# A change to a kernel

A Trainium2 kernel in raw Bass. Each change is traced through the code before it is run; then its result is given, and at the end why.

## The inputs

From the reference program:

~~~python
D_MODEL = 1024
BATCH = 1
SEQ = 256
DEPTH = 2
GRID_W = 64
CTX_LEN = 256
HEAD_DIM = 64
ATTN_DIM = D_MODEL // 2
N_Q_HEADS = ATTN_DIM // HEAD_DIM
N_KV_HEADS = N_Q_HEADS // 4
Q_PER_KV = N_Q_HEADS // N_KV_HEADS
KV_DIM = N_KV_HEADS * HEAD_DIM
GMLP_DIM = D_MODEL - ATTN_DIM
GMLP_GROUP_DIM = 128
N_GMLP_GROUPS = GMLP_DIM // GMLP_GROUP_DIM
CHUNK = 128
MIX_DIM = ATTN_DIM + GMLP_DIM
IN_DIM = ATTN_DIM + 2 * KV_DIM + 2 * GMLP_DIM
FF_DIM = 4 * D_MODEL
Q_BLOCK = 128
ROPE_THETA = 10000.0
EPS = 1e-6
N_MOD = 6
N_DIFF_HEADS = 4
DIFF_V_DIM = 2 * HEAD_DIM
DIFF_QK = N_DIFF_HEADS * 2 * HEAD_DIM
DIFF_WIDTH = N_DIFF_HEADS * DIFF_V_DIM
N_FOX_HEADS = 8
FOX_WIDTH = N_FOX_HEADS * HEAD_DIM
N_BUCKETS = 32
MAX_DISTANCE = 128
N_KEYS = 128
N_EXPERTS = N_KEYS * N_KEYS
PEER_HEADS = 8
PEER_TOPK = 16
PEER_QDIM = 256
PEER_HALF = PEER_QDIM // 2
TOKEN_BLOCK = 128
IN_SIZES = (DIFF_QK, DIFF_QK, DIFF_WIDTH, FOX_WIDTH, FOX_WIDTH, FOX_WIDTH, N_FOX_HEADS, D_MODEL, D_MODEL)
def setup_inputs(seed=0):
    out = dict(first_inputs(seed))
    for name, value in second_inputs(seed + 1).items():
        if name != "x":
            out[name + "_2"] = value
    return out
def setup_inputs(seed=0):
    import zlib
    import numpy as np
    out = dict(_drawn_inputs(seed))
    spreads = {}
    factors = {'norm1_g': 4.072,
     'q_norm_g': 8.0,
     'k_norm_g': 8.0,
     'gmlp_norm_g': 6.82,
     'b_spatial': 6.988,
     'norm2_g': 2.834,
     'norm1_g_2': 7.261,
     'b_forget_2': 8.0,
     'diff_lambda_2': 8.0,
     'diff_subln_g_2': 52.488,
     'norm2_g_2': 59.383,
     'final_norm_g_2': 8.412}
    for name, (base, spread) in spreads.items():
        noise = np.random.default_rng([zlib.crc32(name.encode()), seed]).standard_normal(out[name].shape)
        drawn = base * np.exp(spread * noise) if base else spread * noise
        out[name] = __import__('jax').numpy.asarray(drawn.astype(out[name].dtype))
    for name, factor in factors.items():
        out[name] = (out[name] * factor).astype(out[name].dtype)
    return out
~~~

## The kernel

This version passes the check below. Parts that the changes do not touch are left out, as marked.

~~~python
import math
from contextlib import ExitStack
import numpy as np
import concourse.bass as bass
from concourse import mybir
F32 = mybir.dt.float32
U32 = mybir.dt.uint32
ALU = mybir.AluOpType
ACT = mybir.ActivationFunctionType
AX = mybir.AxisListType
P = 128
D = 1024
KD = D // P
LAYERS = 2
LAT = 2
TILES = 4
SEQ = LAT * P
HD = 64
AH, AKV = 8, 2
QW, KVW, GW = 512, 128, 512
ZW = QW + 2 * KVW
FF = 4 * D
EPS = 1e-6
CH = 512
SLOTS = 4
SCALE = HD ** -0.5
DH, FH = 4, 8
W2IN = 5128
FFCOL = 3072
PH, TOPK, NK = 8, 16, 128
NE = NK * NK
CONSTS = 13
CHUNKS_A, CHUNKS_B = 68, 18
PICKS = PH * TOPK
ROWS = 16
HALF = ROWS // 2
NEG = -1.0e30
REL = 384
def t5_bucket(dist, buckets=32, far=128):
    n = np.maximum(dist, 0)
    exact = buckets // 2
    nf = np.maximum(n, 1).astype(np.float32)
    large = exact + (np.log(nf / np.float32(exact)) / np.float32(math.log(far / exact))
                     * np.float32(buckets - exact)).astype(np.int32)
    return np.where(n < exact, n, np.minimum(large, buckets - 1))
# ... lines 46 to 55 left out
    onehot = np.zeros((33, REL), np.float32)
    onehot[t5_bucket(dist), np.arange(REL)] = dist >= 0
    onehot[32] = np.where(dist >= 0, 0.0, NEG)
# ... lines 59 to 61 left out
    pickv = np.zeros((2, 2, P), np.float32)
    pickv[np.arange(2), np.arange(2)] = 1.0
# ... lines 64 to 70 left out
def build(nc, A, out):
    ctx = ExitStack()
    with ctx:
        ctx.enter_context(nc.allow_non_contiguous_dma("small strided loads"))
        def sb(name, shape, dt=F32):
            return ctx.enter_context(nc.sbuf_tensor(name, shape, dt))
        def sem(name):
            return ctx.enter_context(nc.semaphore(name))
        def spread(ap, axis, n):
            ap = ap.unsqueeze(axis)
            shape = list(ap.shape)
            shape[axis] = n
            return ap.broadcast_to(shape)
        ring = sb("ring", [P, SLOTS, KD * CH])
        x = sb("x", [P, TILES, D])
        hT = sb("hT", [P, KD, TILES * P])
        big = sb("big", [P, 16384])
        gate = sb("gate", [P, 2, 2, D])
        xn = sb("xn", [P, 2, D])
        kT = sb("kT", [P, 2, TILES * P])
        wide = sb("wide", [P, D])
        ggain = sb("ggain", [P, GW])
        wsp = sb("wsp", [P, 4, P])
        wsT = sb("wsT", [P, 4, P])
        eye = sb("eye", [P, P])
        rows = sb("rows", [72, P])
        cols = sb("cols", [P, 72])
        cond = sb("cond", [P, 16])
        pickv = sb("pickv", [2, 2, P])
        rope = sb("rope", [P, LAT, 2, HD])
        modcol = sb("modcol", [P, 4, KD, 2])
        modA = sb("modA", [P, 2, KD, 2])
# ... lines 103 to 113 left out
        rel = sb("rel", [33, DH])
# ... lines 115 to 119 left out
        pick_now = sb("pick_now", [P, 2, HALF], U32)
        bias_rows = nc.dram_tensor("bias_rows", [DH, P, REL], F32).ap()
        h1T = big[:, :].rearrange("p (b t) -> p b t", t=TILES * P)
        modrow = big[0:2, 0:6 * D]
        bmod = big[0:2, 6 * D:12 * D]
        z = big[:, 0:3072].rearrange("p (t n) -> p t n", t=TILES)
        ug = big[:, 3072:7168].rearrange("p (a t n) -> p a t n", a=2, t=TILES)
        gm = big[:, 7168:9216].rearrange("p (t n) -> p t n", t=TILES)
# ... lines 128 to 131 left out
        tB = big[:, 14976:15616]
        qn = big[:, 15616:16384]
        gq = wide[:, 0:640]
        onehot = kT[0:33, 0, 0:REL]
        brow = kT[0:DH, 1, 0:REL]
        dfT = big[:, 0:4096].rearrange("p (a b t) -> p a b t", a=4, b=4)
        dfv = big[:, 4096:6144].rearrange("p (a t n) -> p a t n", a=2, t=LAT)
        sig = big[:, 6144:10240].rearrange("p (a b t) -> p a b t", a=2, b=KD)
# ... lines 140 to 174 left out
        bank = [ctx.enter_context(nc.psum_tensor(f"bank{i}", [P, 512], F32)) for i in range(8)]
        FIRST = ["col", "rel", "mod", "modT", "gate", "xTv", "xTs", "z", "ws", "qkT", "sp", "s",
                 "pT", "o", "mT", "y", "f1", "f2"]
        SECOND = {"BxTv": 4, "BxTs": 4, "proj": 36, "ff": 1, "sk": 1, "Bs": 32, "BpT": 24, "Bo": 4,
                  "yT": 4, "mg": 8, "By": 4, "q2": 16, "sc": 8, "acc": 2}
        filled = {f: sem("filled_" + f) for f in FIRST + list(SECOND)}
        emptied = {f: sem("emptied_" + f) for f in FIRST + list(SECOND)}
        landed = [sem(f"chunk_landed{i}") for i in range(SLOTS)]
        chunk_used = sem("chunk_used")
        consts_in, x_in, bmod_in, wide_in = sem("consts_in"), sem("x_in"), sem("bmod_in"), sem("wide_in")
        bias_out, bias_in, final_in = sem("bias_out"), sem("bias_in"), sem("final_in")
        modA_ready = sem("modA_ready")
        xn_ready, qn_ready, vn_ready = sem("xn_ready"), sem("qn_ready"), sem("vn_ready")
        nm_ready, pv_done, mix_ready = sem("nm_ready"), sem("pv_done"), sem("mix_ready")
        layer_done = sem("layer_done")
        result_ready, out_done = sem("result_ready"), sem("out_done")
        row_in = [sem(f"row_in{i}") for i in range(ROWS)]
        VROWS = [j for j in range(ROWS) if j % 4 == 3]
        PROWS = [j for j in range(ROWS) if j % 4 != 3]
        NV, NP, RUN = len(VROWS), len(PROWS), PICKS // ROWS
        PER = {"Bxn": 4, "ff_z": 1, "ff_e": 1, "c_ready": 1, "p_ready": 32, "w_ready": 8,
# ... lines 196 to 200 left out
        S = {f: sem(f) for f in PER}
# ... lines 202 to 204 left out
        class Side:
            def __init__(self):
                self.layer, self.n, self.held = None, {}, [None] * 8
            def at(self, n, name):
                return n if self.layer is None else self.layer * PER[name] + n
            def next(self, fam):
                self.n[fam] = self.n.get(fam, 0) + 1
                return self.at(self.n[fam], fam)
            def freed(self, b):
                if self.held[b] is None:
                    return (consts_in, 16 * CONSTS) if self.layer is None else (layer_done, self.layer + 1)
                old, n = self.held[b]
                return emptied[old], self.at(n, old)
            def claim(self, fam, b):
                self.n[fam] = self.n.get(fam, 0) + 1
                self.held[b] = (fam, self.n[fam])
                return bank[b]
            def new_layer(self, layer):
                self.layer, self.n, self.held = layer, {}, [None] * 8
        GROUPS, n = [], 0
        for kind, heads, maps in ((0, DH, 2), (1, FH, 1)):
# ... lines 226 to 228 left out
                    n += maps
        GROUP_OF = [g for g, (kind, *_) in enumerate(GROUPS) for _ in range(2 - kind)]
        LAST_GROUP = [3, 7, 15, 23]
        @block.sync
        def _(sp):
            count = 0
            def put(src, slot):
                k, w = src.shape[1], src.shape[2]
                dst = ring[:, slot, 0:k * w].rearrange("p (k n) -> p k n", k=k)
                sp.dma_start(dst, src).then_inc(landed[slot], 16)
            def chunk(src):
                nonlocal count
                if count >= SLOTS:
                    sp.wait_ge(chunk_used, count - SLOTS + 1)
                put(src, count % SLOTS)
                count += 1
            for layer in range(LAYERS):
                w = A["w_mod"][layer].rearrange("(k p) n -> p k n", p=P)
                for c in range(12):
                    chunk(w[:, :, c * CH:(c + 1) * CH])
                w = A["w_in"][layer].rearrange("(k p) n -> p k n", p=P)
                for a, b in ((0, 512), (512, 768), (768, 1280), (1280, 1792)):
                    chunk(w[:, :, a:b])
                w = A["w_out"][layer].rearrange("(k p) n -> p k n", p=P)
                for c in range(2):
                    chunk(w[:, :, c * CH:(c + 1) * CH])
                w = A["w_ff1"][layer].rearrange("(k p) n -> p k n", p=P)
                for c in range(8):
                    chunk(w[:, :, c * CH:(c + 1) * CH])
                w = A["w_ff2"][layer].rearrange("(c k p) n -> c p k n", p=P, k=KD)
                for h in range(2):
                    for c in range(4):
                        chunk(w[c, :, :, h * CH:(h + 1) * CH])
            assert count == CHUNKS_A
            with sp.Fori(0, LAYERS) as l:
                c = 0
                def chunk_of_layer(src):
                    nonlocal c
                    sp.wait_ge(chunk_used, l * CHUNKS_B + CHUNKS_A + max(0, c - SLOTS + 1))
                    sp.nop(nofuse=True)
                    put(src, c % SLOTS)
                    c += 1
                def of_layer(name):
                    w = A[name].rearrange("l (k p) n -> l p k n", p=P)
                    return w[bass.ds(l, 1)].rearrange("l p k n -> (l p) k n")
                w = of_layer("w_in_2")
                for a in (0, 512, 1024, 1536, 2048, 2560, 3080, 3592, 4104, 4616):
                    chunk_of_layer(w[:, :, a:a + CH])
                chunk_of_layer(of_layer("w_diff_o_2"))
                chunk_of_layer(of_layer("w_fox_o_2"))
                for name, m in (("w_out_2", 2), ("w_query_2", 4)):
                    w = of_layer(name)
                    for i in range(m):
                        chunk_of_layer(w[:, :, i * CH:(i + 1) * CH])
                assert c == CHUNKS_B
            sp.wait_ge(result_ready, 1)
            sp.dma_start(out.rearrange("o (t p) n -> (o p) t n", p=P), xn[:, :, :]).then_inc(out_done, 16)
            sp.wait_ge(out_done, 16)
        @block.gpsimd
        def _(pool):
            me = Side()
            def load(dst, src, s):
                pool.dma_start(dst, src).then_inc(s, 16)
            load(eye[:, :], A["eye"], consts_in)
            load(rows[0:8, :], A["c"].rearrange("a (k p) -> (a k) p", p=P), consts_in)
            load(rows[8:16, :], A["c_ctx"].rearrange("(k p) -> k p", p=P), consts_in)
            for i, name in enumerate(("norm1_g", "norm2_g", "norm1_g_2")):
                load(rows[16 + 16 * i:32 + 16 * i, :], A[name].rearrange("l (k p) -> (l k) p", p=P), consts_in)
            load(rows[64:72, :], A["b_spatial"].rearrange("l g p -> (l g) p"), consts_in)
            load(onehot, A["onehot"], consts_in)
            load(rel[0:32, :], A["rel_bias_2"], consts_in)
            load(rel[32:33, :], A["ones4"], consts_in)
            load(pickv[:, :, :], A["pickv"].rearrange("a (b p) -> a b p", b=2), consts_in)
            load(rope[:, :, :, :], A["rope"].rearrange("(t p) (a n) -> p t a n", p=P, a=2), consts_in)
            load(iota[:, :], A["iota16"].broadcast_to([P, 16]), consts_in)
            load(x[:, 0:2, :], A["x"].rearrange("o (t p) n -> (o p) t n", p=P), x_in)
            load(x[:, 2:4, :], A["ctx"].rearrange("o (t p) n -> (o p) t n", p=P), x_in)
            for layer in range(LAYERS):
                if layer:
                    pool.wait_ge(filled["f2"], 2 * TILES)
                load(bmod, A["b_mod"][layer:layer + 1, :].broadcast_to([2, 6 * D]), bmod_in)
                for a in range(AH + AKV):
                    g = A["q_norm_g" if a < AH else "k_norm_g"][layer:layer + 1]
                    load(gq[:, a * HD:(a + 1) * HD], g.broadcast_to([P, HD]), wide_in)
                load(ggain[:, :], A["gmlp_norm_g"][layer:layer + 1].broadcast_to([P, GW]), wide_in)
                load(wsp[:, :, :], A["w_spatial"][layer].rearrange("g p q -> p g q"), wide_in)
                if layer == 0:
                    pool.wait_ge(emptied["rel"], 1)
                    load(bias_rows, spread(brow, 1, P), bias_out)
            pool.wait_ge(bias_out, 16)
            pool.wait_ge(layer_done, 1)
            load(bias, bass.AP(tensor=bias_rows.tensor, offset=P - 1, ap=[[REL - 1, P], [P * REL, DH], [1, SEQ]]), bias_in)
            load(mask, A["mask"], bias_in)
# ... lines 322 to 326 left out
                def of_layer(name):
                    return A[name][bass.ds(l, 1)]
# ... lines 329 to 372 left out
        def _(pe):
            me = Side()
            chunks = 0
            def next_chunk():
                nonlocal chunks
                slot, n = chunks % SLOTS, chunks // SLOTS + 1
                if me.layer is None:
                    pe.wait_ge(landed[slot], 16 * n)
                else:
                    before = len(range(slot, CHUNKS_A, SLOTS))
                    pe.wait_ge(landed[slot], me.at(16 * (n + before), f"landed{slot}"))
                chunks += 1
                return slot
            def fill(fam, ins):
                ins.then_inc(filled[fam], 1)
            read = 0
            def used(m=1):
                nonlocal read
                read += m
            def tell(ins):
                nonlocal read
                if read:
                    ins.then_inc(chunk_used, read)
                    read = 0
            def norm_T(fams, source, ready, tiles, name=None, first=0):
                for t in range(tiles):
                    pe.wait_ge(ready, me.at(first + t + 1, name))
                    for half, fam in enumerate(fams):
                        pe.wait_ge(*me.freed((2 * t + half) % 8))
                        o = me.claim(fam, (2 * t + half) % 8)
                        for b in range(4):
                            k = 4 * half + b
                            last = nc.tensor.transpose(o[:, b * P:(b + 1) * P], source(t)[:, k * P:(k + 1) * P], eye[:, :])
                            if b == 0:
                                tell(last)
                        fill(fam, last)
            def product(o, lhs, rhs):
                n = len(lhs)
                last = None
                for k in range(n):
                    last = nc.tensor.matmul(o, lhs[k], rhs[k], start=k == 0, stop=k == n - 1)
                    if k == 0 and n == KD:
                        tell(last)
                return last
            pe.wait_ge(consts_in, 16 * CONSTS)
            pe.wait_ge(*me.freed(0))
            fill("col", nc.tensor.transpose(me.claim("col", 0)[:, 0:72], rows[:, :], eye[0:72, 0:72]))
            pe.wait_ge(*me.freed(1))
            fill("rel", nc.tensor.matmul(me.claim("rel", 1)[0:DH, 0:REL], rel[:, :], onehot, start=True, stop=True))
            pe.wait_ge(emptied["col"], me.at(1, "col"))
            units, tiles_before = 0, 0
            for layer in range(LAYERS):
                NT = TILES if layer == 0 else LAT
                for c in range(12):
                    slot = next_chunk()
                    pe.wait_ge(*me.freed(c % 8))
                    o = me.claim("mod", c % 8)
                    last = product(o[0:2, :], [cond[:, k::KD] for k in range(KD)],
                                   [ring[:, slot, k * CH:(k + 1) * CH] for k in range(KD)])
                    fill("mod", last)
                    used()
                pe.wait_ge(emptied["mod"], me.at(me.n["mod"], "mod"))
                pe.wait_ge(*me.freed(4))
                o = me.claim("modT", 4)
                for i, kind in enumerate((0, 1, 3, 4)):
                    for k in range(KD):
                        at = (i * KD + k) * 2
                        last = nc.tensor.transpose(o[:, at:at + 2], modrow[:, kind * D + k * P:kind * D + (k + 1) * P],
                                                   eye[0:2, 0:2])
                        if at == 0:
                            tell(last)
                fill("modT", last)
                b = 5
                for g, kind in enumerate((2, 5)):
                    for v in range(2 if layer == 0 else 1):
                        for half in range(2):
                            pe.wait_ge(*me.freed(b % 8))
                            o = me.claim("gate", b % 8)
                            at = kind * D + half * CH
                            fill("gate", nc.tensor.matmul(o[:, :], pickv[:, v, :], modrow[:, at:at + CH],
                                                          start=True, stop=True))
                            b += 1
                norm_T(("xTv", "xTs"), lambda t: xn[:, t % 2, :], xn_ready, TILES, first=tiles_before)
# ... lines 456 to 459 left out
                for c in range(4):
                    slot, w = next_chunk(), (512, 256, 512, 512)[c]
                    for t in range(TILES if c == 1 else NT):
                        pe.wait_ge(*me.freed(b % 8))
                        o = me.claim("z", b % 8)
                        last = product(o[:, 0:w], [hT[:, k, t * P:(t + 1) * P] for k in range(KD)],
# ... lines 466 to 500 left out
                N = NT * AH
# ... lines 502 to 541 left out
                for half in range(2):
                    slot = next_chunk()
                    for t in range(NT):
                        pe.wait_ge(*me.freed((half * NT + t) % 8))
                        o = me.claim("y", (half * NT + t) % 8)
                        last = product(o[:, :], [hT[:, k, t * P:(t + 1) * P] for k in range(KD)],
# ... lines 548 to 554 left out
                for c in range(8):
                    slot = next_chunk()
                    for i in range(4):
                        pe.wait_ge(*me.freed((c * 4 + i) % 8))
                        o = me.claim("f1", (c * 4 + i) % 8)
                        last = product(o[:, 0:NT * P],
                                       [ring[:, slot, k * CH + i * P:k * CH + (i + 1) * P] for k in range(KD)],
                                       [hT[:, k, 0:NT * P] for k in range(KD)])
                        fill("f1", last)
                    used()
                for half in range(2):
                    outs = []
                    for t in range(NT):
                        pe.wait_ge(*me.freed(half * NT + t))
                        outs.append(me.claim("f2", half * NT + t))
                    for c in range(4):
                        slot = next_chunk()
                        if half == 0:
                            pe.wait_ge(emptied["f1"], me.at(me.n["f1"] - 32 + 8 * (c + 1), "f1"))
                        for t in range(NT):
                            for k in range(KD):
# ... lines 576 to 580 left out
                            if c == 3:
                                fill("f2", last)
                        used()
            tell(pe.drain())
            with pe.Fori(0, LAYERS) as l:
                me.new_layer(l)
                chunks = 0
# ... lines 588 to 591 left out
                b = 4
                def columns(fam, slot, block, w=CH):
                    nonlocal b
                    pe.wait_ge(*me.freed(b % 8))
                    o = me.claim(fam, b % 8)
                    last = product(o[:, 0:SEQ], [ring[:, slot, k * w + block * P:k * w + (block + 1) * P] for k in range(KD)],
                                   [h2[:, k, :] for k in range(KD)])
                    fill(fam, last)
                    b += 1
                    return last
# ... lines 602 to 749 left out
        def _(act):
            me = Side()
            def free(fam, ins):
                ins.then_inc(emptied[fam], 1)
            act.wait_ge(filled["col"], me.next("col"))
            nc.scalar.activation(cols[:, :], bank[0][:, 0:72], ACT.Copy)
            free("col", nc.scalar.activation(cond[:, :], bank[0][:, 0:16], ACT.Silu))
            act.wait_ge(filled["rel"], me.next("rel"))
            free("rel", nc.scalar.activation(brow, bank[1][0:DH, 0:REL], ACT.Copy))
            units = 0
            for layer in range(LAYERS):
                NT = TILES if layer == 0 else LAT
                b = 5
                for g in range(2):
                    for v in range(2 if layer == 0 else 1):
                        for half in range(2):
                            act.wait_ge(filled["gate"], me.next("gate"))
                            free("gate", nc.scalar.activation(gate[:, g, v, half * CH:(half + 1) * CH],
                                                              bank[b % 8][:, :], ACT.Copy))
                            b += 1
                def norm_evac(which, tiles):
                    act.wait_ge(modA_ready, layer + 1)
                    for t in range(tiles):
                        act.wait_ge(filled["xTs"], me.next("xTs"))
                        for i in range(4):
                            k = 4 + i
                            last = nc.scalar.activation(hT[:, k, t * P:(t + 1) * P],
                                                        bank[(2 * t + 1) % 8][:, i * P:(i + 1) * P], ACT.Identity,
                                                        bias=modcol[:, 2 * which, k, t // 2:t // 2 + 1],
                                                        scale=modA[:, which, k, t // 2:t // 2 + 1])
                        free("xTs", last)
                norm_evac(0, TILES)
                b = 0
                for c in range(4):
                    for t in range(TILES if c == 1 else NT):
# ... lines 785 to 793 left out
                act.wait_ge(filled["ws"], me.next("ws"))
                free("ws", nc.scalar.activation(wsT[:, :, :].rearrange("p g n -> p (g n)"), bank[b % 8][:, :], ACT.Copy))
                b += 1
                if layer == 0:
                    act.wait_ge(bias_out, 16)
                for t in range(TILES):
                    if t < NT:
                        act.wait_ge(filled["qkT"], me.next("qkT"))
# ... lines 802 to 809 left out
                N = NT * AH
# ... lines 811 to 924 left out
        def _(dve):
            me = Side()
            v = nc.vector
            def flush():
                return dve.drain()
            def free(fam, ins):
                ins.then_inc(emptied[fam], 1)
            def rstd(o, i, n):
                w = i.shape[1]
                m, y, a, b = (nw[:, k, 0:w] for k in range(4))
                v.tensor_scalar(m, i, 1.0 / n, EPS, ALU.mult, ALU.add)
                flush()
                v.tensor_single_scalar(a.bitcast(U32), m.bitcast(U32), 1, ALU.logical_shift_right)
                flush()
                v.tensor_scalar(y.bitcast(U32), a.bitcast(U32), -1.0, float(0x5F3759DF), ALU.mult, ALU.add)
                flush()
                for step in range(3):
                    v.tensor_tensor(a, y, y, ALU.mult)
                    flush()
                    v.scalar_tensor_tensor(b, a, -0.5, m, ALU.mult, ALU.mult)
                    flush()
                    v.scalar_tensor_tensor(y if step < 2 else o, b, 1.5, y, ALU.add, ALU.mult)
                    flush()
            def row_stats(tiles):
                for t in range(tiles):
                    v.tensor_tensor_reduce(out=xn[:, t % 2, :], in0=x[:, t, :], in1=x[:, t, :], scale=1.0,
                                           scalar=0.0, op0=ALU.mult, op1=ALU.add, accum_out=ss[:, t:t + 1])
                    if t % 2:
                        flush()
                rstd(rst[:, 0:tiles], ss[:, 0:tiles], D)
            def row_norm(t, o):
                return v.tensor_scalar(o, x[:, t, :], rst[:, t:t + 1], None, ALU.mult)
            dve.wait_ge(emptied["col"], me.at(1, "col"))
            dve.wait_ge(x_in, 32)
            v.memset(st[:, :], 1.0)
            flush()
            transposed, units = 0, 0
            for layer in range(LAYERS):
                NT = TILES if layer == 0 else LAT
                dve.wait_ge(bmod_in, 16 * (layer + 1))
                for c in range(12):
                    dve.wait_ge(filled["mod"], me.next("mod"))
                    at = slice(c * CH, (c + 1) * CH)
                    free("mod", v.tensor_tensor(modrow[:, at], bank[c % 8][0:2, :], bmod[:, at], ALU.add))
                dve.wait_ge(filled["modT"], me.next("modT"))
                free("modT", v.tensor_copy(modcol[:, :, :, :].rearrange("p a k v -> p (a k v)"), bank[4][:, 0:64]))
                flush()
                for which in range(2):
                    g = cols[:, 16 + 16 * which + 8 * layer:24 + 16 * which + 8 * layer]
                    v.scalar_tensor_tensor(modA[:, which, :, :], modcol[:, 2 * which + 1, :, :], 1.0,
                                           spread(g, 2, 2), ALU.add, ALU.mult)
                flush().then_inc(modA_ready, 1)
                def norm(which, tiles):
                    nonlocal transposed
                    if transposed:
                        dve.wait_ge(filled["xTs"], transposed)
                    row_stats(tiles)
                    for t in range(tiles + 1):
                        if t < tiles:
                            if transposed + t - 2 >= 0:
                                dve.wait_ge(filled["xTs"], transposed + t - 1)
                            row_norm(t, xn[:, t % 2, :]).then_inc(xn_ready, 1)
                        if t >= 1:
                            dve.wait_ge(filled["xTv"], me.next("xTv"))
                            u = t - 1
                            for i in range(4):
                                last = v.tensor_scalar(hT[:, i, u * P:(u + 1) * P], bank[2 * u % 8][:, i * P:(i + 1) * P],
                                                       modA[:, which, i, u // 2:u // 2 + 1],
                                                       modcol[:, 2 * which, i, u // 2:u // 2 + 1], ALU.mult, ALU.add)
                            free("xTv", last)
                    transposed += tiles
# ... lines 996 to 998 left out
                def heads(ap, t):
                    return ap[:, (0 if t < NT else AH) * HD:(AH + AKV) * HD].rearrange("p (h n) -> p h n", n=HD)
                def head_stats(t):
                    return st[:, t * 10 + (0 if t < NT else AH):t * 10 + 10]
# ... lines 1003 to 1071 left out
                N = NT * AH
                def attn_out(t):
                    w = rs[:, t * AH:(t + 1) * AH]
                    dve.wait_ge(pv_done, units + (t + 1) * AH)
                    v.reciprocal(rr[:, :], w)
                    flush()
                    free("o", v.tensor_tensor(z[:, t, 0:512].rearrange("p (h n) -> p h n", n=HD),
                                              bank[6 + t % 2][:, :].rearrange("p (h n) -> p h n", n=HD),
                                              spread(rr[:, :], 2, HD), ALU.mult))
                    flush().then_inc(mix_ready, 1)
# ... lines 1082 to 1093 left out
                def gated(fam, which, at, banks):
                    for half in range(2):
                        for t in range(NT):
                            dve.wait_ge(filled[fam], me.next(fam))
                            cut = slice(half * CH, (half + 1) * CH)
                            tmp = xn[:, t % 2, 0:CH]
                            free(fam, v.tensor_tensor(tmp, bank[banks(half, t)][:, :], gate[:, which, t // 2, cut], ALU.mult))
                            flush()
                            v.tensor_tensor(x[:, t, cut], x[:, t, cut], tmp, ALU.add)
                            flush()
                gated("y", 0, 0, lambda half, t: (half * NT + t) % 8)
                norm(1, NT)
                for c in range(32):
                    dve.wait_ge(filled["f1"], me.next("f1"))
                    s = bank[c % 8][:, 0:NT * P]
                    v.tensor_scalar(xn[:, c % 2, 0:NT * P], s, 0.0, None, ALU.max)
                    flush()
                    free("f1", v.tensor_tensor(h1T[:, c, 0:NT * P], s, xn[:, c % 2, 0:NT * P], ALU.mult))
                gated("f2", 1, 0, lambda half, t: half * NT + t)
            v.memset(layerE[:, :], 0.0)
            flush().then_inc(layer_done, 1)
            dve.wait_ge(bias_in, 32)
            with dve.Fori(0, LAYERS) as l:
# ... lines 1117 to 1120 left out
                for t in range(LAT):
                    row_norm(t, xn[:, t, :]).then_inc(S["Bxn"], 1)
                for t in range(LAT):
                    dve.wait_ge(filled["BxTv"], me.next("BxTv"))
# ... lines 1125 to 1338 left out
def used():
    raise NotImplementedError
_INS = ["x", "c", "ctx", "c_ctx", "w_mod", "b_mod", "norm1_g", "w_in", "q_norm_g", "k_norm_g",
# ... lines 1342 to 1345 left out
def kernel(**inputs):
# ... lines 1347 to 1351 left out
    for name, a in {**named, **constants()}.items():
        arrays[f"in_{name}"] = a
        views[name] = nc.dram_tensor(f"in_{name}", a.shape, mybir.dt.from_np(a.dtype), kind="ExternalInput").ap()
    out = nc.dram_tensor("out_x", (1, SEQ, D), F32, kind="ExternalOutput").ap()
# ... lines 1356 to 1359 left out
~~~

## The check

Each version is built for the chip and then run in the instruction-level simulator with its race detector on. The run must end, and the outputs must be finite and agree with the reference within bounds. A version can fail by a data race, a semaphore race, a deadlock, NaN or inf, wrong values, a read of memory that it has not written, or a refusal by the build. The simulator fills memory that was never written with NaN and refuses most reads of bytes that still belong to an earlier tile.

## Change 1, to the kernel above

~~~diff
--- before.py
+++ after.py
@@ -29,7 +29,7 @@
 FFCOL = 3072
 PH, TOPK, NK = 8, 16, 128
 NE = NK * NK
-CONSTS = 13
+VECTORS, CONSTS = 7, 9
 CHUNKS_A, CHUNKS_B = 68, 18
 PICKS = PH * TOPK
 ROWS = 16
@@ -95,8 +95,8 @@
         eye = sb("eye", [P, P])
         rows = sb("rows", [72, P])
         cols = sb("cols", [P, 72])
-        cond = sb("cond", [P, 16])
-        pickv = sb("pickv", [2, 2, P])
+        cond = sb("cond", [P, KD, 32])
+        pickv = sb("pickv", [P, 2, P])
         rope = sb("rope", [P, LAT, 2, HD])
         modcol = sb("modcol", [P, 4, KD, 2])
         modA = sb("modA", [P, 2, KD, 2])
@@ -120,8 +120,9 @@
         pick_now = sb("pick_now", [P, 2, HALF], U32)
         bias_rows = nc.dram_tensor("bias_rows", [DH, P, REL], F32).ap()
         h1T = big[:, :].rearrange("p (b t) -> p b t", t=TILES * P)
-        modrow = big[0:2, 0:6 * D]
-        bmod = big[0:2, 6 * D:12 * D]
+        modrow = [kT[:, 0, :], kT[:, 1, :], wsT[:, :, :].rearrange("p g n -> p (g n)")]
+        bmod = [wide[:, 0:CH], wide[:, CH:2 * CH], ggain[:, :]]
+        modt = xn[:, :, CH:2 * CH]
         z = big[:, 0:3072].rearrange("p (t n) -> p t n", t=TILES)
         ug = big[:, 3072:7168].rearrange("p (a t n) -> p a t n", a=2, t=TILES)
         gm = big[:, 7168:9216].rearrange("p (t n) -> p t n", t=TILES)
@@ -132,8 +133,8 @@
         tB = big[:, 14976:15616]
         qn = big[:, 15616:16384]
         gq = wide[:, 0:640]
-        onehot = kT[0:33, 0, 0:REL]
-        brow = kT[0:DH, 1, 0:REL]
+        onehot = hT[0:33, 4, 0:REL]
+        brow = hT[0:DH, 5, 0:REL]
         dfT = big[:, 0:4096].rearrange("p (a b t) -> p a b t", a=4, b=4)
         dfv = big[:, 4096:6144].rearrange("p (a t n) -> p a t n", a=2, t=LAT)
         sig = big[:, 6144:10240].rearrange("p (a b t) -> p a b t", a=2, b=KD)
@@ -181,9 +182,9 @@
         emptied = {f: sem("emptied_" + f) for f in FIRST + list(SECOND)}
         landed = [sem(f"chunk_landed{i}") for i in range(SLOTS)]
         chunk_used = sem("chunk_used")
-        consts_in, x_in, bmod_in, wide_in = sem("consts_in"), sem("x_in"), sem("bmod_in"), sem("wide_in")
+        vectors_in, consts_in, x_in, bmod_in, wide_in = sem("vectors_in"), sem("consts_in"), sem("x_in"), sem("bmod_in"), sem("wide_in")
         bias_out, bias_in, final_in = sem("bias_out"), sem("bias_in"), sem("final_in")
-        modA_ready = sem("modA_ready")
+        cond_zero, modA_ready = sem("cond_zero"), sem("modA_ready")
         xn_ready, qn_ready, vn_ready = sem("xn_ready"), sem("qn_ready"), sem("vn_ready")
         nm_ready, pv_done, mix_ready = sem("nm_ready"), sem("pv_done"), sem("mix_ready")
         layer_done = sem("layer_done")
@@ -229,6 +230,8 @@
                     n += maps
         GROUP_OF = [g for g, (kind, *_) in enumerate(GROUPS) for _ in range(2 - kind)]
         LAST_GROUP = [3, 7, 15, 23]
+        COLUMN = {0: 0, 1: 1, 3: 2, 4: 3}
+        SHIFTS = [[(kind, half) for kind in COLUMN for half in range(2) if (2 * kind + half) % 4 == g] for g in range(4)]
         @block.sync
         def _(sp):
             count = 0
@@ -242,10 +245,11 @@
                     sp.wait_ge(chunk_used, count - SLOTS + 1)
                 put(src, count % SLOTS)
                 count += 1
+            def mod_chunk(layer, c):
+                chunk(A["w_mod"][layer].rearrange("(k p) n -> p k n", p=P)[:, :, c * CH:(c + 1) * CH])
+            for c in range(12):
+                mod_chunk(0, c)
             for layer in range(LAYERS):
-                w = A["w_mod"][layer].rearrange("(k p) n -> p k n", p=P)
-                for c in range(12):
-                    chunk(w[:, :, c * CH:(c + 1) * CH])
                 w = A["w_in"][layer].rearrange("(k p) n -> p k n", p=P)
                 for a, b in ((0, 512), (512, 768), (768, 1280), (1280, 1792)):
                     chunk(w[:, :, a:b])
@@ -255,10 +259,14 @@
                 w = A["w_ff1"][layer].rearrange("(k p) n -> p k n", p=P)
                 for c in range(8):
                     chunk(w[:, :, c * CH:(c + 1) * CH])
+                    if layer == 0:
+                        mod_chunk(1, c)
                 w = A["w_ff2"][layer].rearrange("(c k p) n -> c p k n", p=P, k=KD)
                 for h in range(2):
                     for c in range(4):
                         chunk(w[c, :, :, h * CH:(h + 1) * CH])
+                        if layer == 0 and h == 0:
+                            mod_chunk(1, 8 + c)
             assert count == CHUNKS_A
             with sp.Fori(0, LAYERS) as l:
                 c = 0
@@ -289,24 +297,21 @@
             me = Side()
             def load(dst, src, s):
                 pool.dma_start(dst, src).then_inc(s, 16)
-            load(eye[:, :], A["eye"], consts_in)
-            load(rows[0:8, :], A["c"].rearrange("a (k p) -> (a k) p", p=P), consts_in)
-            load(rows[8:16, :], A["c_ctx"].rearrange("(k p) -> k p", p=P), consts_in)
-            for i, name in enumerate(("norm1_g", "norm2_g", "norm1_g_2")):
-                load(rows[16 + 16 * i:32 + 16 * i, :], A[name].rearrange("l (k p) -> (l k) p", p=P), consts_in)
-            load(rows[64:72, :], A["b_spatial"].rearrange("l g p -> (l g) p"), consts_in)
             load(onehot, A["onehot"], consts_in)
             load(rel[0:32, :], A["rel_bias_2"], consts_in)
             load(rel[32:33, :], A["ones4"], consts_in)
-            load(pickv[:, :, :], A["pickv"].rearrange("a (b p) -> a b p", b=2), consts_in)
+            for q in range(4):
+                load(pickv[32 * q:32 * q + 2, :, :], A["pickv"].rearrange("a (b p) -> a b p", b=2), consts_in)
             load(rope[:, :, :, :], A["rope"].rearrange("(t p) (a n) -> p t a n", p=P, a=2), consts_in)
             load(iota[:, :], A["iota16"].broadcast_to([P, 16]), consts_in)
-            load(x[:, 0:2, :], A["x"].rearrange("o (t p) n -> (o p) t n", p=P), x_in)
-            load(x[:, 2:4, :], A["ctx"].rearrange("o (t p) n -> (o p) t n", p=P), x_in)
             for layer in range(LAYERS):
                 if layer:
-                    pool.wait_ge(filled["f2"], 2 * TILES)
-                load(bmod, A["b_mod"][layer:layer + 1, :].broadcast_to([2, 6 * D]), bmod_in)
+                    pool.wait_ge(emptied["sp"], me.at(TILES, "sp"))
+                for c in range(12):
+                    q = 32 * (c % 4)
+                    load(bmod[c // 4][q:q + 2, :], A["b_mod"][layer:layer + 1, c * CH:(c + 1) * CH].broadcast_to([2, CH]),
+                         bmod_in)
+                pool.wait_ge(emptied["mod"], me.at(12 * (layer + 1), "mod"))
                 for a in range(AH + AKV):
                     g = A["q_norm_g" if a < AH else "k_norm_g"][layer:layer + 1]
                     load(gq[:, a * HD:(a + 1) * HD], g.broadcast_to([P, HD]), wide_in)
@@ -414,42 +419,54 @@
                     if k == 0 and n == KD:
                         tell(last)
                 return last
-            pe.wait_ge(consts_in, 16 * CONSTS)
+            pe.wait_ge(vectors_in, 16 * VECTORS)
             pe.wait_ge(*me.freed(0))
             fill("col", nc.tensor.transpose(me.claim("col", 0)[:, 0:72], rows[:, :], eye[0:72, 0:72]))
-            pe.wait_ge(*me.freed(1))
-            fill("rel", nc.tensor.matmul(me.claim("rel", 1)[0:DH, 0:REL], rel[:, :], onehot, start=True, stop=True))
             pe.wait_ge(emptied["col"], me.at(1, "col"))
+            def modulation(b):
+                slot = next_chunk()
+                pe.wait_ge(*me.freed(b))
+                o = me.claim("mod", b)
+                for i in range(2):
+                    for g in range(4):
+                        k = 2 * g + i
+                        last = nc.tensor.matmul(o[32 * g:32 * g + 32, :], cond[:, k, :], ring[:, slot, k * CH:(k + 1) * CH],
+                                                start=i == 0, stop=i == 1)
+                        if i == g == 0:
+                            tell(last)
+                fill("mod", last)
+                used()
+            for c in range(12):
+                modulation(c % 8)
+            pe.wait_ge(consts_in, 16 * CONSTS)
+            pe.wait_ge(*me.freed(5))
+            fill("rel", nc.tensor.matmul(me.claim("rel", 5)[0:DH, 0:REL], rel[:, :], onehot, start=True, stop=True))
             units, tiles_before = 0, 0
             for layer in range(LAYERS):
                 NT = TILES if layer == 0 else LAT
-                for c in range(12):
-                    slot = next_chunk()
-                    pe.wait_ge(*me.freed(c % 8))
-                    o = me.claim("mod", c % 8)
-                    last = product(o[0:2, :], [cond[:, k::KD] for k in range(KD)],
-                                   [ring[:, slot, k * CH:(k + 1) * CH] for k in range(KD)])
-                    fill("mod", last)
-                    used()
-                pe.wait_ge(emptied["mod"], me.at(me.n["mod"], "mod"))
-                pe.wait_ge(*me.freed(4))
-                o = me.claim("modT", 4)
-                for i, kind in enumerate((0, 1, 3, 4)):
-                    for k in range(KD):
-                        at = (i * KD + k) * 2
-                        last = nc.tensor.transpose(o[:, at:at + 2], modrow[:, kind * D + k * P:kind * D + (k + 1) * P],
-                                                   eye[0:2, 0:2])
-                        if at == 0:
-                            tell(last)
-                fill("modT", last)
-                b = 5
+                pe.wait_ge(emptied["mod"], me.at(12 * (layer + 1), "mod"))
+                for g in range(4):
+                    q = 32 * g
+                    pe.wait_ge(*me.freed(1 + g))
+                    o = me.claim("modT", 1 + g)
+                    for n, (kind, half) in enumerate(SHIFTS[g]):
+                        c = 2 * kind + half
+                        for i in range(4):
+                            last = nc.tensor.matmul(o[:, 8 * n + 2 * i:8 * n + 2 * i + 2],
+                                                    modrow[c // 4][q:q + 2, i * P:(i + 1) * P], eye[q:q + 2, q:q + 2],
+                                                    start=True, stop=True)
+                            if g == n == i == 0:
+                                tell(last)
+                    fill("modT", last)
+                b = 6
                 for g, kind in enumerate((2, 5)):
                     for v in range(2 if layer == 0 else 1):
                         for half in range(2):
+                            c = kind * 2 + half
+                            q = 32 * (c % 4)
                             pe.wait_ge(*me.freed(b % 8))
                             o = me.claim("gate", b % 8)
-                            at = kind * D + half * CH
-                            fill("gate", nc.tensor.matmul(o[:, :], pickv[:, v, :], modrow[:, at:at + CH],
+                            fill("gate", nc.tensor.matmul(o[:, :], pickv[q:q + 2, v, :], modrow[c // 4][q:q + 2, :],
                                                           start=True, stop=True))
                             b += 1
                 norm_T(("xTv", "xTs"), lambda t: xn[:, t % 2, :], xn_ready, TILES, first=tiles_before)
@@ -555,13 +572,15 @@
                 for c in range(8):
                     slot = next_chunk()
                     for i in range(4):
-                        pe.wait_ge(*me.freed((c * 4 + i) % 8))
-                        o = me.claim("f1", (c * 4 + i) % 8)
+                        pe.wait_ge(*me.freed((c * 4 + i) % 7))
+                        o = me.claim("f1", (c * 4 + i) % 7)
                         last = product(o[:, 0:NT * P],
                                        [ring[:, slot, k * CH + i * P:k * CH + (i + 1) * P] for k in range(KD)],
                                        [hT[:, k, 0:NT * P] for k in range(KD)])
                         fill("f1", last)
                     used()
+                    if layer == 0:
+                        modulation(7)
                 for half in range(2):
                     outs = []
                     for t in range(NT):
@@ -581,6 +600,8 @@
                             if c == 3:
                                 fill("f2", last)
                         used()
+                        if layer == 0 and half == 0:
+                            modulation(7)
             tell(pe.drain())
             with pe.Fori(0, LAYERS) as l:
                 me.new_layer(l)
@@ -751,15 +772,26 @@
             me = Side()
             def free(fam, ins):
                 ins.then_inc(emptied[fam], 1)
+            def load(dst, src, s):
+                act.dma_start(dst, src).then_inc(s, 16)
+            load(eye[:, :], A["eye"], vectors_in)
+            load(rows[0:8, :], A["c"].rearrange("a (k p) -> (a k) p", p=P), vectors_in)
+            load(rows[8:16, :], A["c_ctx"].rearrange("(k p) -> k p", p=P), vectors_in)
+            for i, name in enumerate(("norm1_g", "norm2_g", "norm1_g_2")):
+                load(rows[16 + 16 * i:32 + 16 * i, :], A[name].rearrange("l (k p) -> (l k) p", p=P), vectors_in)
+            load(rows[64:72, :], A["b_spatial"].rearrange("l g p -> (l g) p"), vectors_in)
+            load(x[:, 0:2, :], A["x"].rearrange("o (t p) n -> (o p) t n", p=P), x_in)
+            load(x[:, 2:4, :], A["ctx"].rearrange("o (t p) n -> (o p) t n", p=P), x_in)
             act.wait_ge(filled["col"], me.next("col"))
             nc.scalar.activation(cols[:, :], bank[0][:, 0:72], ACT.Copy)
-            free("col", nc.scalar.activation(cond[:, :], bank[0][:, 0:16], ACT.Silu))
+            act.wait_ge(cond_zero, 1)
+            free("col", nc.scalar.activation(cond[:, :, 0:2], bank[0][:, 0:16].rearrange("p (v k) -> p k v", v=2), ACT.Silu))
             act.wait_ge(filled["rel"], me.next("rel"))
-            free("rel", nc.scalar.activation(brow, bank[1][0:DH, 0:REL], ACT.Copy))
+            free("rel", nc.scalar.activation(brow, bank[5][0:DH, 0:REL], ACT.Copy))
             units = 0
             for layer in range(LAYERS):
                 NT = TILES if layer == 0 else LAT
-                b = 5
+                b = 6
                 for g in range(2):
                     for v in range(2 if layer == 0 else 1):
                         for half in range(2):
@@ -778,6 +810,8 @@
                                                         bias=modcol[:, 2 * which, k, t // 2:t // 2 + 1],
                                                         scale=modA[:, which, k, t // 2:t // 2 + 1])
                         free("xTs", last)
+                if layer == 0:
+                    act.wait_ge(bias_out, 16)
                 norm_evac(0, TILES)
                 b = 0
                 for c in range(4):
@@ -794,8 +828,6 @@
                 act.wait_ge(filled["ws"], me.next("ws"))
                 free("ws", nc.scalar.activation(wsT[:, :, :].rearrange("p g n -> p (g n)"), bank[b % 8][:, :], ACT.Copy))
                 b += 1
-                if layer == 0:
-                    act.wait_ge(bias_out, 16)
                 for t in range(TILES):
                     if t < NT:
                         act.wait_ge(filled["qkT"], me.next("qkT"))
@@ -954,20 +986,39 @@
                 rstd(rst[:, 0:tiles], ss[:, 0:tiles], D)
             def row_norm(t, o):
                 return v.tensor_scalar(o, x[:, t, :], rst[:, t:t + 1], None, ALU.mult)
+            v.memset(cond[:, :, :], 0.0).then_inc(cond_zero, 1)
             dve.wait_ge(emptied["col"], me.at(1, "col"))
             dve.wait_ge(x_in, 32)
             v.memset(st[:, :], 1.0)
-            flush()
+            def modulation(c, b):
+                q = 32 * (c % 4)
+                dve.wait_ge(filled["mod"], me.next("mod"))
+                row, spare = modrow[c // 4][q:q + 2, :], [modt[q:q + 2, i, :] for i in range(2)]
+                v.tensor_copy(row, bank[b][0:2, :])
+                v.tensor_copy(spare[0], bank[b][32:34, :])
+                v.tensor_copy(spare[1], bank[b][64:66, :])
+                flush()
+                v.tensor_tensor(row, row, spare[0], ALU.add)
+                flush()
+                v.tensor_copy(spare[0], bank[b][96:98, :])
+                v.tensor_tensor(row, row, spare[1], ALU.add)
+                flush()
+                v.tensor_tensor(row, row, spare[0], ALU.add)
+                flush()
+                free("mod", v.tensor_tensor(row, row, bmod[c // 4][q:q + 2, :], ALU.add))
+                flush()
+            dve.wait_ge(bmod_in, 16 * 12)
+            for c in range(12):
+                modulation(c, c % 8)
             transposed, units = 0, 0
             for layer in range(LAYERS):
                 NT = TILES if layer == 0 else LAT
-                dve.wait_ge(bmod_in, 16 * (layer + 1))
-                for c in range(12):
-                    dve.wait_ge(filled["mod"], me.next("mod"))
-                    at = slice(c * CH, (c + 1) * CH)
-                    free("mod", v.tensor_tensor(modrow[:, at], bank[c % 8][0:2, :], bmod[:, at], ALU.add))
-                dve.wait_ge(filled["modT"], me.next("modT"))
-                free("modT", v.tensor_copy(modcol[:, :, :, :].rearrange("p a k v -> p (a k v)"), bank[4][:, 0:64]))
+                for g in range(4):
+                    dve.wait_ge(filled["modT"], me.next("modT"))
+                    for n, (kind, half) in enumerate(SHIFTS[g]):
+                        last = v.tensor_copy(modcol[:, COLUMN[kind], 4 * half:4 * half + 4, :],
+                                             bank[1 + g][:, 8 * n:8 * n + 8].rearrange("p (k v) -> p k v", v=2))
+                    free("modT", last)
                 flush()
                 for which in range(2):
                     g = cols[:, 16 + 16 * which + 8 * layer:24 + 16 * which + 8 * layer]
@@ -1105,10 +1156,17 @@
                 norm(1, NT)
                 for c in range(32):
                     dve.wait_ge(filled["f1"], me.next("f1"))
-                    s = bank[c % 8][:, 0:NT * P]
+                    s = bank[c % 7][:, 0:NT * P]
                     v.tensor_scalar(xn[:, c % 2, 0:NT * P], s, 0.0, None, ALU.max)
                     flush()
                     free("f1", v.tensor_tensor(h1T[:, c, 0:NT * P], s, xn[:, c % 2, 0:NT * P], ALU.mult))
+                    if layer == 0 and c % 4 == 3:
+                        if c == 3:
+                            dve.wait_ge(bmod_in, 2 * 16 * 12)
+                        modulation(c // 4, 7)
+                if layer == 0:
+                    for c in range(8, 12):
+                        modulation(c, 7)
                 gated("f2", 1, 0, lambda half, t: half * NT + t)
             v.memset(layerE[:, :], 0.0)
             flush().then_inc(layer_done, 1)
~~~

### Trace

1. Hunks in order.
- `VECTORS, CONSTS = 7, 9`; new semaphores `vectors_in`, `cond_zero`.
- `cond` becomes [128, 8, 32], `pickv` [128, 2, 128].
- `modrow` moves to `kT[:,0]`, `kT[:,1]`, `wsT`; `bmod` to `wide` halves and `ggain`; `modt = xn[:, :, 512:1024]`.
- `onehot`, `brow` move to `hT[:,4]`, `hT[:,5]`.
- `SHIFTS`, `COLUMN` tables.
- SP: layer 1 `w_mod` chunks interleaved with `w_ff1` and `w_ff2`.
- Pool: 4 `pickv` loads, 12 `bmod` loads per layer, new waits on `emptied["sp"]` and `emptied["mod"]`.
- PE: column-tiled `modulation`; "rel" to bank 5; "modT" to banks 1–4; "gate" from bank 6; "f1" on banks `% 7`; `modulation(7)` inside f1 and f2.
- ACT: loads of `eye`, `rows`, `x`; wait on `cond_zero`; `bias_out` wait moved up.
- DVE: memset of `cond`; `modulation(c, b)`; "modT" evacuation; f1 banks `% 7`; layer 1 modulations.

2. Counts. `vectors_in`: eye, c, c_ctx, three gains, b_spatial = 7. `consts_in`: onehot, two `rel`, four `pickv`, rope, iota = 9. Chunks: 12 + (4+2+16+12) + (4+2+8+8) = 68 = `CHUNKS_A`. SP order in ff2 for h=0 is chunk, mod, chunk, mod; PE calls `modulation(7)` after each `used()`, so both sides consume in the same order.

3. First bank claims. `freed` with `held[b] is None` still returns `(consts_in, 16 * CONSTS)`, so the "col" transpose waits for Pool's nine loads as well. Those loads have no waits, so 144 is reached. `cond`: the DVE memset increments `cond_zero`, ACT waits for it before the Silu, and PE waits `emptied["col"]` ≥ 1 before reading.

4. Layer 0 modulation. Matmul (i, g) writes `o[32g:32g+32]` with k = 2g+i, `start` on i = 0. The Trainium skill, "PSUM — Partial Sum Buffer", states that the zero region is bank × written quadrants and groups in different quadrants are independent. The four partial sums over k pairs {0,1}…{6,7} are added by DVE from partitions 0, 32, 64, 96. Each `tensor_tensor` has both SBUF inputs at partition q. The copy into `spare[0]` follows a `flush()` after its last read. `cond[:, k, v]` takes column v·8+k, matching `rows[0:8]` = c and `rows[8:16]` = c_ctx.

5. "modT". `SHIFTS[0]` = (0,0),(4,0); [1] = (0,1),(4,1); [2] = (1,0),(3,0); [3] = (1,1),(3,1). For (3,0), c = 6 and 6 % 4 = 2, so its rows sit at q = 64 = 32g. Each row tile g gets its own bank 1+g, and `eye[q:q+2, q:q+2]` is a 2×2 identity starting at the same partition as the stationary operand. Bank 5 held mod 6 when "rel" claims it, and `freed(5)` waits for it. Gate c = 4, 5, 10, 11 gives q = 0, 32, 64, 96, each on a separate bank.

6. `brow` in `hT[0:4, 5]`. Pool reads it in the `bias_rows` DMA; ACT writes `hT[:, 4..7]` in `norm_evac` only after `act.wait_ge(bias_out, 16)`. DVE writes only `hT[:, 0..3]` there. `onehot` in `hT[:,4]` is read by the rel matmul, which ACT has waited for through `filled["rel"]`. Pool reaches the bias load after `emptied["mod"]` ≥ 12 and `emptied["rel"]` ≥ 1, and neither depends on `norm_evac`, so no cycle forms here.

7. Layer 1 `bmod` and `modrow` storage. Pool waits `emptied["sp"]` ≥ 4 before overwriting `wide` and `ggain`; the "sp" and attention lines are left out. `modrow` writes into `kT` and `wsT` come during f1, after PE's layer 0 attention. `modt` uses `xn[.., 512:1024]` while f1 uses `xn[:, c % 2, 0:512]`; the ranges are disjoint.

8. f1 with bank 7 reserved. PE: four f1 products on banks (4c+i) % 7, then `modulation(7)`, "mod" numbers 13–20. DVE: after c = 3, 7, …, 31 it runs `modulation(c // 4, 7)`. For chunk 1, `freed(7)` waits `emptied["mod"]` ≥ 13, which DVE gives after f1 number 4. The two streams alternate consistently through mod 20.

9. f2, layer 0, NT = 4. Is bank 7 free of f2 while half 0 runs? Half 0 claims banks `half * NT + t` = 0–3. After each chunk PE claims bank 7 for mod 21, 22, 23, 24. `freed(7)` for mod 22 waits `emptied["mod"]` ≥ 21. DVE runs `for c in range(8, 12): modulation(c, 7)` before `gated("f2")`, so it answers 21–24 without needing f2. At c = 3 the `fill("f2")` calls precede mod 24; DVE handles mod 24, then the f2 tiles. Half 1 claims banks 4–7; `freed(7)` holds ("mod", 24) and waits for DVE's free of it. No overlap and no cycle.

10. `h1T` in `big` no longer collides with `modrow` or `bmod`, both moved out of `big`. The old Pool wait on `filled["f2"]` guarded `bmod` in `big`; it also preceded the layer 1 loads of `gq`, `ggain`, `wsp`. These now follow `emptied["mod"]` ≥ 24, the free on the last add that reads `bmod`; earlier adds are drained by `flush()`. `wsp` was last read by "ws" in layer 0, well upstream of mod 24 on PE.

11. `tell` and `used` in `modulation`. `tell(last)` sits on the first matmul (i = g = 0) and releases the previous chunk's slot. The Trainium skill, "TensorE: Matmul & The Clock Gate", states that matmuls complete in program order, column tiles included. In f1 the previous chunk was read as the stationary operand by matmuls that complete earlier, so the release is ordered. After mod 12 of layer 0, `read` = 1 is told at the first "modT" matmul. The f2 inner lines, which would tell the mod chunk's release, are left out. Could the release lag stall SP? With 4 slots, chunk n needs `chunk_used` ≥ n−3; `next_chunk` for n happens when n−1 chunks are told, enough even with a lag of two.

12. `bmod_in`: DVE waits 192, then 384. The second batch is issued only after Pool passed `emptied["mod"]` ≥ 12, which follows DVE's wait for 192, so each wait is the full count of one batch.

13. Neighbours on DVE. The removed `flush()` after `v.memset(st…)` is replaced by the first flush in `modulation`. `gated("f2")` writes `xn[:, t % 2, 0:512]`, apart from `modt`. In `modulation` at c = 3, `modt` writes `xn[0:2, :, 512:1024]`, last read by PE's norm transposes; DVE's `filled["f1"]` wait is on later matmuls. In layer 1, "modT" and "gate" read `modrow` after `emptied["mod"]` ≥ 24; ACT's rewrite of `wsT` waits `filled["ws"]`, later than those matmuls, and `kT` is rewritten after `filled["qkT"]`. ACT's `gate` writes in layer 1 against DVE's `gated("f2")` reads: PE first passes `freed(1..4)` (f2 numbers 2–5), then `freed(6)` = f2 number 7 and `freed(7)` = number 8. First gate write: g=0, half 0, untouched by f2 reads, which use `gate[:, 1]`. The g=1 writes use banks 0, 1 after `freed(7)` saw all eight frees.

14. Space: `cond` adds 960 bytes per partition; `pickv` keeps 1 KiB per partition.

15. No fault follows from the printed lines. The riskiest access is the shared bank 7 between "mod" and f2 half 1, closed by `pe.wait_ge(*me.freed(half * NT + t))` resolving to `emptied["mod"]` ≥ 24. Residual risk lies in the left-out "sp" lines that guard `wide` and `ggain`. The forecast is a pass.

Verdict before the run: it passes the check (chance of passing: 70 in 100).

### Result

The version passed the check.

## Why change 1 passed

A near version failed with a data race:

~~~text
PsumBankConflict: PSUM bank conflict (core 0): PE WRITE(bank4) and the earlier PE WRITE(bank4) both use PSUM bank 4, partitions 0-31, and nothing orders them: the earlier instruction is PE instruction #102 and engine PE is only synchronized with PE instructions through #97. PSUM collision: two Tensor Engine matmuls from different row tiles (stationary operands at SBUF partitions 0 and 32, tiling mode 32x128) write the same PSUM bank quadrant (partitions 0-127 and 0-127) without ordering. The PE array runs different row tiles of one tiling mode concurrently; on trn2 this is NRT error 1004 (PSUM_COLLISION) at 4 or more fp32 columns per matmul and silently wrong sums at 1-2 columns.
[cut]
~~~

From that version to this one:

~~~diff
--- before.py
+++ after.py
@@ -231,4 +231,6 @@
         GROUP_OF = [g for g, (kind, *_) in enumerate(GROUPS) for _ in range(2 - kind)]
         LAST_GROUP = [3, 7, 15, 23]
+        COLUMN = {0: 0, 1: 1, 3: 2, 4: 3}
+        SHIFTS = [[(kind, half) for kind in COLUMN for half in range(2) if (2 * kind + half) % 4 == g] for g in range(4)]
         @block.sync
         def _(sp):
@@ -444,16 +446,17 @@
                 NT = TILES if layer == 0 else LAT
                 pe.wait_ge(emptied["mod"], me.at(12 * (layer + 1), "mod"))
-                pe.wait_ge(*me.freed(4))
-                o = me.claim("modT", 4)
-                for i, kind in enumerate((0, 1, 3, 4)):
-                    for k in range(KD):
-                        at = (i * KD + k) * 2
-                        c, cut = divmod(kind * D + k * P, CH)
-                        q = 32 * (c % 4)
-                        last = nc.tensor.matmul(o[:, at:at + 2], modrow[c // 4][q:q + 2, cut:cut + P], eye[q:q + 2, q:q + 2],
-                                                start=True, stop=True)
-                        if at == 0:
-                            tell(last)
-                fill("modT", last)
+                for g in range(4):
+                    q = 32 * g
+                    pe.wait_ge(*me.freed(1 + g))
+                    o = me.claim("modT", 1 + g)
+                    for n, (kind, half) in enumerate(SHIFTS[g]):
+                        c = 2 * kind + half
+                        for i in range(4):
+                            last = nc.tensor.matmul(o[:, 8 * n + 2 * i:8 * n + 2 * i + 2],
+                                                    modrow[c // 4][q:q + 2, i * P:(i + 1) * P], eye[q:q + 2, q:q + 2],
+                                                    start=True, stop=True)
+                            if g == n == i == 0:
+                                tell(last)
+                    fill("modT", last)
                 b = 6
                 for g, kind in enumerate((2, 5)):
@@ -1011,6 +1014,10 @@
             for layer in range(LAYERS):
                 NT = TILES if layer == 0 else LAT
-                dve.wait_ge(filled["modT"], me.next("modT"))
-                free("modT", v.tensor_copy(modcol[:, :, :, :].rearrange("p a k v -> p (a k v)"), bank[4][:, 0:64]))
+                for g in range(4):
+                    dve.wait_ge(filled["modT"], me.next("modT"))
+                    for n, (kind, half) in enumerate(SHIFTS[g]):
+                        last = v.tensor_copy(modcol[:, COLUMN[kind], 4 * half:4 * half + 4, :],
+                                             bank[1 + g][:, 8 * n:8 * n + 8].rearrange("p (k v) -> p k v", v=2))
+                    free("modT", last)
                 flush()
                 for which in range(2):
~~~

The weakest place is the "modT" step. The change spreads `modrow` over partitions `q = 32 * (c % 4)`, so the stationary operand `modrow[c // 4][q:q + 2, ...]` starts at 0, 32, 64 or 96: four row tiles. The rule comes from the Trainium skill, "PSUM — Partial Sum Buffer": different row tiles must not write one bank × quadrant at once, and software must order them; column tiles may share a bank. The message states the same row-tile rule.

The near version kept `o = me.claim("modT", 4)` for all 32 matmuls. The first four use q = 0, the fifth q = 32, with no wait between, and each writes partitions 0-127. That matches "stationary operands at SBUF partitions 0 and 32" in bank 4; #102 is likely one of the q = 0 matmuls. The original kernel also used bank 4, but all its operands started at partition 0.

This version claims `me.claim("modT", 1 + g)`, and `SHIFTS[g]` holds only chunks with `(2 * kind + half) % 4 == g`, so each bank sees one row tile, 8 matmuls each. Reuse of a bank follows `pe.wait_ge(*me.freed(1 + g))`. The chip: not run.

The trace in hindsight. Step 5 decided it: "Each row tile g gets its own bank 1+g". Step 7 is wrong in one detail: only the `kT` parts of `modrow` (c = 0 to 7) are written during f1, while `wsT` is `modrow[2]` (c = 8 to 11) and is written after DVE's f1 loop, alongside f2 half 0; both still follow layer 0 attention, so its conclusion stands. Step 9's bank 7 sharing was named riskiest, but the near version broke at "modT". Steps 7 and 11 rested on left-out lines: the "sp" and attention code guarding `wide`, `ggain`, `kT` and `wsT`, and the f2 inner `tell`. Step 13's `kT` rewrite after `filled["qkT"]` also rests on left-out lines. The pass settles these for the simulator only.

To carry over. When a change moves a matmul's stationary operand to start partitions 32, 64 or 96, list the PSUM bank and quadrants each such matmul writes, and check that in each bank × quadrant the matmuls of one tiling mode are on one row tile or that a wait or an explicit drain separates the tiles.
